# A change to a kernel

A Trainium2 kernel in Tile. Each change is traced through the code before it is run; then its result is given, and at the end why.

## The inputs

From the reference program:

~~~python
D_MODEL = 1024
BATCH = 1
SEQ = 1024
DEPTH = 2
N_EVEN = (DEPTH + 1) // 2
N_ODD = DEPTH // 2
EPS = 1e-6
DA_HEADS = 4
DA_HEAD_DIM = 64
DA_V_DIM = 2 * DA_HEAD_DIM
DA_QK_WIDTH = DA_HEADS * 2 * DA_HEAD_DIM
DA_V_WIDTH = DA_HEADS * DA_V_DIM
ROPE_THETA = 10000.0
Q_BLOCK = 128
SG_GROUPS = 4
SG_CHUNK = 128
SG_GROUP_DIM = 128
SG_WIDTH = SG_GROUPS * SG_GROUP_DIM
AB_IN_WIDTH = 2 * DA_QK_WIDTH + DA_V_WIDTH + 2 * SG_WIDTH
AB_OUT_WIDTH = DA_V_WIDTH + SG_WIDTH
CONV_INNER = D_MODEL
CONV_WIDTH = 31
FFN_HIDDEN = 2816
FFN_CONV_WIDTH = 3
kernel_name = "hybrid_diffattn_sgmlp_conformer_convffn"
_first_inputs = setup_inputs
_narrow_inputs = setup_inputs
~~~

The reference program's inputs, by name, type and shape:

~~~text
x: float32 [1, 1024, 1024]
norm_mix_g: float32 [2, 1024]
norm_ffn_g: float32 [2, 1024]
ab_w_in: float32 [1, 1024, 2560]
ab_w_out: float32 [1, 1024, 1024]
diff_lq1: float32 [1, 64]
diff_lk1: float32 [1, 64]
diff_lq2: float32 [1, 64]
diff_lk2: float32 [1, 64]
diff_subln_g: float32 [1, 128]
sg_ln_g: float32 [1, 512]
sg_ln_b: float32 [1, 512]
sg_w: float32 [1, 4, 128, 128]
sg_b: float32 [1, 4, 128]
conv_w_in: float32 [1, 1024, 2048]
conv_b_in: float32 [1, 2048]
conv_dw_w: float32 [1, 31, 1024]
conv_dw_b: float32 [1, 1024]
conv_ln_g: float32 [1, 1024]
conv_ln_b: float32 [1, 1024]
conv_w_out: float32 [1, 1024, 1024]
conv_b_out: float32 [1, 1024]
ffn_w_up: float32 [2, 1024, 5632]
ffn_dw_w: float32 [2, 3, 5632]
ffn_dw_b: float32 [2, 5632]
ffn_w_down: float32 [2, 2816, 1024]
final_norm_g: float32 [1024]
~~~

## The kernel

This version passes the check below.

~~~python
from contextlib import ExitStack
import numpy as np
import concourse.bass as bass
import concourse.tile as tile
from concourse import mybir
from concourse._compat import with_exitstack
from concourse.masks import make_identity
F32 = mybir.dt.float32
F32R = mybir.dt.float32r
I32 = mybir.dt.int32
BF16 = mybir.dt.bfloat16
AF = mybir.ActivationFunctionType
ALU = mybir.AluOpType
AX = mybir.AxisListType
PSUM = bass.MemoryType.PSUM
DRAM = bass.MemoryType.DRAM
P = 128
S = 1024
D = 1024
NT = S // P
DT = D // P
CH = 512
NCH = S // CH
TPC = CH // P
EPS = 1e-6
HID = 2816
HT = HID // P
CW = 31
PAD = CW - 1
NEG = -1e30
LAMBDA_INIT = 0.2
ROOT_K = 1.0 / (16 * 1.000313 ** 2)
ROOT_MAGIC = float(0x1FBB4F2E)
COL_ENGINES = ((("act", "dve"),) * 2, (("act", "pool"),) * 2)
DOWN_ENGINES = (("act", "pool"), ("act", "pool"))
PH_ENGINES = (("act", "dve"), ("act", "dve"))
POOL_TAPS = 7
WRAW = 4
WHL = 8
ROWS = 5
PRE0, PRE0_LATE = 6, 2
PRE1, PRE1_LATE = 8, 2
DP = HT // 2
DEPTH = 3
S2 = 5
S4 = 3
YB = 12
@with_exitstack
def trunk_kernel(ctx: ExitStack, tc: tile.TileContext, x, norm_mix_g, norm_ffn_g, ab_w_in, ab_w_out,
                 diff_lq1, diff_lk1, diff_lq2, diff_lk2, diff_subln_g, sg_ln_g, sg_ln_b, sg_w, sg_b,
                 conv_w_in, conv_b_in, conv_dw_w, conv_dw_b, conv_ln_g, conv_ln_b, conv_w_out,
                 conv_b_out, ffn_w_up, ffn_dw_w, ffn_dw_b, ffn_w_down, final_norm_g, rope, out):
    nc = tc.nc
    x_in = x[0]
    out_v = out[0]
    const = ctx.enter_context(tc.tile_pool(name="const", bufs=1))
    big = ctx.enter_context(tc.tile_pool(name="big", bufs=2))
    xpool = ctx.enter_context(tc.tile_pool(name="xpool", bufs=2))
    wraw = ctx.enter_context(tc.tile_pool(name="wraw", bufs=WRAW))
    whl = ctx.enter_context(tc.tile_pool(name="whl", bufs=WHL))
    small = ctx.enter_context(tc.tile_pool(name="small", bufs=3))
    wk = ctx.enter_context(tc.tile_pool(name="wk", bufs=1))
    dram = ctx.enter_context(tc.tile_pool(name="dram", bufs=1, space=DRAM))
    ps2 = ctx.enter_context(tc.tile_pool(name="ps2", bufs=1, space=PSUM))
    ps1 = ctx.enter_context(tc.tile_pool(name="ps1", bufs=2, space=PSUM))
    def bank():
        return ps1.tile([P, 512], F32, tag="pm", name="bank", bufs=4)
    def sbank():
        return ps1.tile([P, 512], F32, tag="pa", name="sbank")
    def bank2():
        return ps2.tile([P, 1024], F32, tag="ps2", name="bank2")
    def s2(shape, dt=F32):
        return wk.tile(shape, dt, tag="s2", name="s2", bufs=S2)
    def s4(shape, dt=F32):
        return wk.tile(shape, dt, tag="s4", name="s4", bufs=S4)
    def run(steps):
        for f in steps:
            f()
    def interleave(main, shadow, start=0.0, end=1.0):
        n, k = len(main), 0
        for i, f in enumerate(main):
            f()
            frac = ((i + 1) / n - start) / (end - start)
            while k < len(shadow) and frac > 0 and k < frac * len(shadow):
                shadow[k]()
                k += 1
        run(shadow[k:])
    def spread(steps, n):
        return [g for f in steps for g in [f] + [lambda: None] * (n - 1)]
    ident = const.tile([P, P], F32, name="ident")
    make_identity(nc, ident)
    identr = const.tile([P, P], F32R, name="identr")
    nc.vector.tensor_copy(out=identr, in_=ident)
    def rows_to_cols(dst, loads):
        n = sum(c for _, c in loads)
        st = wk.tile([P, P], F32, tag="rtc", name="rtc", bufs=2)
        r = 0
        for ap, c in loads:
            nc.sync.dma_start(out=st[r:r + c, :], in_=ap)
            r += c
        ps = sbank()
        nc.tensor.transpose(ps[:, :n], st[:n, :], ident[:n, :n])
        nc.vector.tensor_copy(out=dst, in_=ps[:, :n])
    def split_hi_lo(raw, hl_hi, hl_lo, hi_eng="act", lo_eng="pool"):
        if hi_eng == "act":
            nc.scalar.copy(out=hl_hi, in_=raw)
        else:
            nc.vector.tensor_copy(out=hl_hi, in_=raw)
        eng = nc.gpsimd if lo_eng == "pool" else nc.vector
        eng.tensor_sub(out=hl_lo, in0=raw, in1=hl_hi.bitcast(F32))
    def stream(load, engines=(("act", "pool"), ("act", "pool"))):
        raw = wraw.tile([P, 1024], F32, tag="raw", name="raw")
        load(raw)
        halves = []
        for h in range(2):
            hl = whl.tile([P, 2, 512], F32R, tag="whl", name="hl")
            split_hi_lo(raw[:, h * 512:(h + 1) * 512], hl[:, 0, :], hl[:, 1, :], *engines[h])
            halves.append(hl)
        return halves
    PASSES = ((0, 0), (0, 1), (1, 0))
    def load_gain(ap):
        g = wk.tile([P, D], F32, tag="gain", name="gain", bufs=1)
        nc.sync.dma_start(out=g, in_=ap.partition_broadcast(P))
        return g
    def rstd_of(ss, scale, n, tag, out=None):
        v = [small.tile([P, n], F32, tag=f"{tag}v{i}", name="v") for i in range(2)]
        for vi, k in zip(v, (ROOT_K, 0.25)):
            nc.vector.tensor_scalar(out=vi, in0=ss, scalar1=scale * k, scalar2=EPS * k, op0=ALU.mult, op1=ALU.add)
        y = small.tile([P, n], F32, tag=tag + "y", name="y")
        nc.vector.tensor_scalar(out=y.bitcast(I32), in0=v[0].bitcast(I32), scalar1=0.5, scalar2=ROOT_MAGIC,
                                op0=ALU.mult, op1=ALU.add)
        q = small.tile([P, n], F32, tag=tag + "q", name="q")
        for vi in v:
            nc.vector.reciprocal(out=q, in_=y)
            if n <= 2:
                for k in range(n):
                    nc.vector.scalar_tensor_tensor(out=y[:, k:k + 1], in0=q[:, k:k + 1], scalar=vi[:, k:k + 1],
                                                   in1=y[:, k:k + 1], op0=ALU.mult, op1=ALU.add)
            else:
                nc.vector.tensor_mul(out=q, in0=q, in1=vi)
                nc.vector.tensor_add(out=y, in0=y, in1=q)
        out = y if out is None else out
        nc.vector.reciprocal(out=out, in_=y)
        return out
    def rms_tile(xt, gain, junk, out=None, keep=None):
        ss = small.tile([P, 1], F32, tag="ss", name="ss")
        nc.scalar.activation(out=junk, in_=xt.rearrange("p (j c) -> p j c", c=P), func=AF.Square, accum_out=ss)
        r = rstd_of(ss, 1.0 / D, 1, "n", keep)
        if out is None:
            out = wk.tile([P, D], F32, tag="xn", name="xn", bufs=1)
        nc.vector.scalar_tensor_tensor(out=out, in0=xt, scalar=r, in1=gain, op0=ALU.mult, op1=ALU.mult)
        return out
    def new_big():
        return big.tile([P, 2, DT, CH], F32R, tag="big", name="big")
    def tok(t):
        return slice((t % TPC) * P, (t % TPC + 1) * P)
    def transpose_split(src, dst, t, half_bank=None):
        if half_bank:
            for h in range(2):
                ps = half_bank()
                for k in range(4):
                    d = h * 4 + k
                    nc.tensor.transpose(ps[:, k * P:(k + 1) * P], src[:, d * P:(d + 1) * P], ident)
                psv = ps.rearrange("p (j c) -> p j c", c=P)
                hi = dst[:, 0, h * 4:h * 4 + 4, tok(t)]
                nc.scalar.copy(out=hi, in_=psv)
                nc.vector.tensor_sub(out=dst[:, 1, h * 4:h * 4 + 4, tok(t)], in0=psv, in1=hi.bitcast(F32))
            return
        ps = bank2()
        for d in range(DT):
            nc.tensor.transpose(ps[:, d * P:(d + 1) * P], src[:, d * P:(d + 1) * P], ident)
        psv = ps.rearrange("p (j c) -> p j c", c=P)
        hi = dst[:, 0, :, tok(t)]
        nc.scalar.copy(out=hi, in_=psv)
        nc.vector.tensor_sub(out=dst[:, 1, :, tok(t)], in0=psv, in1=hi.bitcast(F32))
    def norm_steps(c, src, gain_ap, dst, in_place=False, hb=None, keep=None, spill=None):
        def f(t):
            xt = src(t)
            if t % TPC == 0:
                dst["gain"] = load_gain(gain_ap)
                dst[c] = new_big()
            junk = dst[c][:, 0, :, tok(t)]
            if spill is not None:
                nc.sync.dma_start(out=spill[t * P:(t + 1) * P, :], in_=xt)
            xn = rms_tile(xt, dst["gain"], junk, xt if in_place else None, None if keep is None else keep[:, t:t + 1])
            transpose_split(xn, dst[c], t, hb)
        return [lambda t=t: f(t) for t in range(c * TPC, (c + 1) * TPC)]
    delayed = []
    def flush():
        while delayed:
            delayed.pop(0)()
    def col_steps(load, hT, c, fin, early=False):
        units = []
        def f(t):
            if t is None or not units:
                units_of()
            if t is None:
                return
            late = [delayed.pop(0)] if len(delayed) >= DEPTH else []
            mm(t, late)
        def units_of():
            for dp in range(DT // 2):
                units.extend(stream(lambda raw: load(raw, dp), COL_ENGINES[dp % 2]))
        def mm(t, late):
            ps = bank()
            n = 0
            for d in range(DT):
                for sa, sw in PASSES:
                    nc.tensor.matmul(ps, lhsT=hT[c][:, sa, d, tok(t)], rhs=units[d][:, sw, :],
                                     start=(n == 0), stop=(n == 3 * DT - 1))
                    n += 1
            run(late)
            after = fin(ps, t)
            if after:
                delayed.append(after)
        steps = [lambda t=t: f(t) for t in range(c * TPC, (c + 1) * TPC)]
        return [lambda: f(None)] + steps if early else steps
    def plain_cols(w, c0):
        def f(raw, dp):
            nc.sync.dma_start(out=raw.rearrange("p (two c) -> p two c", two=2),
                              in_=w[dp * 256:(dp + 1) * 256, c0:c0 + 512].rearrange("(two p) c -> p two c", p=P))
        return f
    def two_cols(w, c0, c1):
        def f(raw, dp):
            rv = raw.rearrange("p (two c) -> p two c", two=2)
            for i, c in enumerate((c0, c1)):
                nc.sync.dma_start(out=rv[:, :, i * 256:(i + 1) * 256],
                                  in_=w[dp * 256:(dp + 1) * 256, c:c + 256].rearrange("(two p) c -> p two c", p=P))
        return f
    def chan_unit(w, ct):
        hl = stream(lambda raw: nc.sync.dma_start(
            out=raw.rearrange("p (d c) -> p d c", c=P),
            in_=w[:, ct * P:(ct + 1) * P].rearrange("(d p) c -> p d c", p=P)))
        return [h.rearrange("p s (d c) -> p s d c", c=P) for h in hl]
    def chan_mm(hv, hT, ps=None):
        ps = bank() if ps is None else ps
        n = 0
        for d in range(DT):
            for sw, sa in PASSES:
                nc.tensor.matmul(ps, lhsT=hv[d // 4][:, sw, d % 4, :], rhs=hT[:, sa, d, :], start=(n == 0), stop=(n == 3 * DT - 1))
                n += 1
        return ps
    xr = {}
    def xtile(t):
        return xr[t // TPC][:, t % TPC, :]
    og = dram.tile([S, D], F32, name="og")
    vd = dram.tile([S, 512], F32, name="vd")
    kd = dram.tile([P, 8, S], F32, name="kd")
    qd = dram.tile([P, 8, 2, S], F32, name="qd")
    xd = [dram.tile([S, D], F32, name=f"xd{l}") for l in range(2)]
    phd = [dram.tile([P, HT, S], F32, name=f"phd{l}") for l in range(2)]
    rn = [const.tile([P, NT], F32, name=f"rn{l}") for l in range(2)]
    M = ExitStack()
    mp = M.enter_context(tc.tile_pool(name="mix", bufs=1))
    hT0 = {}
    def x_load(t):
        xt = mp.tile([P, D], F32, tag="e", name="xt", bufs=3)
        nc.sync.dma_start(out=xt, in_=x_in[t * P:(t + 1) * P, :])
        return xt
    w_in = ab_w_in[0]
    def v_fin(ps, t):
        vt = s2([P, 512])
        nc.scalar.copy(out=vt, in_=ps)
        nc.sync.dma_start(out=vd[t * P:(t + 1) * P, :], in_=vt)
    def v_steps(c, early=False):
        return col_steps(plain_cols(w_in, 1024), hT0, c, v_fin, early)
    ns, vs = norm_steps(0, x_load, norm_mix_g[0], hT0, True, sbank), v_steps(0, True)
    ns[0]()
    vs[0]()
    for i in range(1, TPC):
        ns[i]()
        vs[i]()
    vs[TPC]()
    def qk_fin(hp):
        def f(ps, t):
            psv = ps.rearrange("p (a m c) -> p a m c", a=2, c=64)
            tab = mp.tile([P, 2, 2, 64], F32, tag="tab", name="tab", bufs=1)
            nc.sync.dma_start(out=tab, in_=rope[t * P:(t + 1) * P])
            t1 = s2([P, 2, 4, 64])
            t2 = s2([P, 2, 4, 64])
            nc.vector.tensor_tensor(out=t1, in0=psv, in1=tab[:, 0].unsqueeze(2).to_broadcast([P, 2, 4, 64]), op=ALU.mult)
            for h in range(2):
                o = slice(h * 32, h * 32 + 32)
                i = slice(32 - h * 32, 64 - h * 32)
                nc.vector.tensor_tensor(out=t2[:, :, :, o], in0=psv[:, :, :, i],
                                        in1=tab[:, 1, :, o].unsqueeze(2).to_broadcast([P, 2, 4, 32]), op=ALU.mult)
            nc.vector.tensor_add(out=t1, in0=t1, in1=t2)
            rq = s4([P, 4, 3, 64], F32R)
            rk = s2([P, 4, 2, 64], F32R)
            for r, a in ((rq, 0), (rk, 1)):
                split_hi_lo(t1[:, a], r[:, :, 0, :], r[:, :, 1, :])
            nc.scalar.copy(out=rq[:, :, 2, :], in_=t1[:, 0])
            def second():
                qab = s4([P, 4, 2, P])
                for g in range(2):
                    pq = bank()
                    for i in range(4):
                        m, b = g * 2 + i // 2, i % 2
                        nc.tensor.transpose(pq[:, i * P:(i + 1) * P].bitcast(F32R), rq[:, m, b:b + 2, :], identr)
                    nc.scalar.copy(out=qab[:, g * 2:g * 2 + 2], in_=pq.rearrange("p (m b c) -> p m b c", b=2, c=P))
                pk = bank()
                for m in range(4):
                    nc.tensor.transpose(pk[:, m * P:(m + 1) * P].bitcast(F32R), rk[:, m, :, :], identr)
                kst = s2([P, 4, P])
                nc.vector.tensor_copy(out=kst, in_=pk.rearrange("p (m c) -> p m c", c=P))
                tsl = slice(t * P, (t + 1) * P)
                msl = slice(hp * 4, hp * 4 + 4)
                nc.sync.dma_start(out=kd[:, msl, tsl], in_=kst)
                for b in range(2):
                    nc.sync.dma_start(out=qd[:, msl, b, tsl], in_=qab[:, :, b, :])
            return second
        return f
    def att_steps(c, h):
        st = {}
        nk = (c + 1) * CH
        def load():
            flush()
            qk = xpool.tile([P, 4096], F32R, tag="x16", name="qk")
            st["k"] = qk[:, 0:2048].rearrange("p (m t) -> p m t", m=2)
            st["q"] = qk[:, 2048:4096].rearrange("p (m b t) -> p m b t", m=2, b=2)
            nc.gpsimd.dma_start(out=st["k"][:, :, :nk], in_=kd[:, 2 * h:2 * h + 2, :nk])
            nc.gpsimd.dma_start(out=st["q"], in_=qd[:, 2 * h:2 * h + 2, :, c * CH:(c + 1) * CH])
            st["v"] = []
            for u in range(c + 1):
                vh = mp.tile([P, TPC, P], F32, tag="vh", name="vh", bufs=2)
                nc.sync.dma_start(out=vh, in_=vd[u * CH:(u + 1) * CH, h * P:(h + 1) * P].rearrange("(t p) e -> p t e", p=P))
                st["v"].append(vh)
            st["o"] = mp.tile([P, TPC, P], F32, tag="o4", name="o4", bufs=1)
            st["ss"] = small.tile([P, TPC], F32, tag="ss4", name="ss4")
        def unit(i):
            if i % TPC == 0:
                load()
            kA, q, v = st["k"], st["q"], st["v"]
            j = i % TPC
            L = (i + 1) * P
            nh = 1 if L <= 512 else 2
            n = L // nh
            es = []
            sm = small.tile([P, 2], F32, tag="sm", name="sm")
            nm = small.tile([P, 2], F32, tag="nm", name="nm")
            sc = None
            for m in range(2):
                if nh == 2 or m == 0:
                    sc = bank2()
                for u in range(nh):
                    o0 = (u if nh == 2 else m) * 512
                    o = sc[:, o0:o0 + n]
                    ksl = slice(u * n, (u + 1) * n)
                    nc.tensor.matmul(o, lhsT=q[:, m, 0, tok(i)], rhs=kA[:, m, ksl], start=True, stop=False)
                    if u == nh - 1:
                        nc.tensor.matmul(o[:, n - P:n], lhsT=identb, rhs=maskb, start=False, stop=False)
                    nc.tensor.matmul(o, lhsT=q[:, m, 1, tok(i)], rhs=kA[:, m, ksl], start=False, stop=True)
                scv = sc.rearrange("p (u c) -> p u c", u=2)[:, :, :n]
                if nh == 2:
                    nc.vector.tensor_reduce(out=nm[:, m:m + 1], in_=scv, axis=AX.XY, op=ALU.max, negate=True)
                elif m == 1:
                    nc.vector.tensor_reduce(out=nm, in_=scv, axis=AX.X, op=ALU.max, negate=True)
                if nh == 2 or m == 1:
                    for mm in ((m,) if nh == 2 else (0, 1)):
                        if nh == 2 or mm == 0:
                            et = mp.tile([P, S], F32, tag="e", name="e", bufs=3)
                        e = et if nh == 2 else et[:, mm * 512:(mm + 1) * 512]
                        nc.scalar.activation(out=e[:, :L].rearrange("p (u c) -> p u c", u=nh),
                                             in_=scv if nh == 2 else scv[:, mm:mm + 1, :], func=AF.Exp,
                                             bias=nm[:, mm:mm + 1], accum_out=sm[:, mm:mm + 1])
                        es.append(e)
            rs = small.tile([P, 2], F32, tag="rs", name="rs")
            nc.vector.reciprocal(out=rs, in_=sm)
            cf = small.tile([P, 1], F32, tag="cf", name="cf")
            nc.vector.scalar_tensor_tensor(out=cf, in0=sm[:, 0:1], scalar=nlam, in1=rs[:, 1:2],
                                           op0=ALU.mult, op1=ALU.mult)
            nc.vector.scalar_tensor_tensor(out=es[0][:, :L], in0=es[1][:, :L], scalar=cf, in1=es[0][:, :L],
                                           op0=ALU.mult, op1=ALU.add)
            aT = mp.tile([P, S], F32, tag="aT", name="aT", bufs=1)
            for u in range(0, i + 1, 4):
                w = min(4, i + 1 - u)
                pt = sbank()
                for k in range(w):
                    nc.tensor.transpose(pt[:, k * P:(k + 1) * P], es[0][:, (u + k) * P:(u + k + 1) * P], ident)
                nc.scalar.copy(out=aT[:, u * P:(u + w) * P], in_=pt[:, :w * P])
            po = sbank()
            for kb in range(i + 1):
                nc.tensor.matmul(po[:, :P], lhsT=aT[:, kb * P:(kb + 1) * P], rhs=v[kb // TPC][:, kb % TPC, :],
                                 start=(kb == 0), stop=(kb == i))
            osl = st["o"][:, j, :]
            nc.vector.tensor_scalar_mul(out=osl, in0=po[:, :P], scalar1=rs[:, 0:1])
            nc.scalar.activation(out=po[:, P:2 * P], in_=osl, func=AF.Square, accum_out=st["ss"][:, j:j + 1])
            if j == TPC - 1:
                r = rstd_of(st["ss"], 1.0 / P, TPC, "o")
                for k in range(TPC):
                    nc.vector.scalar_tensor_tensor(out=st["o"][:, k, :], in0=st["o"][:, k, :], scalar=r[:, k:k + 1],
                                                   in1=g08, op0=ALU.mult, op1=ALU.mult)
                nc.sync.dma_start(out=og[c * CH:(c + 1) * CH, h * P:(h + 1) * P].rearrange("(t p) e -> p t e", p=P),
                                  in_=st["o"])
        return [lambda i=i: unit(i) for i in range(c * TPC, (c + 1) * TPC)]
    def gate_fin(j):
        st = {}
        def f(ps, t):
            if t % TPC == 0:
                lngb = mp.tile([P, 2, 256], F32, tag="lngb", name="lngb", bufs=1)
                nc.sync.dma_start(out=lngb[:, 0, :], in_=sg_ln_g[0, j * 256:(j + 1) * 256].partition_broadcast(P))
                nc.sync.dma_start(out=lngb[:, 1, :], in_=sg_ln_b[0, j * 256:(j + 1) * 256].partition_broadcast(P))
                st["gb"] = lngb
            lngb = st["gb"]
            mv = small.tile([P, 2, 2], F32, tag="mv4", name="mv4", bufs=2)
            uz = s2([P, 512])
            nc.scalar.activation(out=uz, in_=ps, func=AF.Gelu_apprx_tanh)
            zn = uz[:, 256:512]
            for g in range(2):
                bs = small.tile([P, 6], F32, tag="bst", name="bst")
                nc.vector.bn_stats(out=bs, in_=zn[:, g * P:(g + 1) * P])
                nc.vector.bn_aggr(out=mv[:, g, :], in_=bs)
            r = rstd_of(mv[:, :, 1], 1.0, 2, "z")
            for g in range(2):
                zg = zn[:, g * P:(g + 1) * P]
                nc.vector.tensor_scalar(out=zg, in0=zg, scalar1=mv[:, g, 0:1], scalar2=r[:, g:g + 1],
                                        op0=ALU.subtract, op1=ALU.mult)
            nc.vector.tensor_mul(out=zn, in0=zn, in1=lngb[:, 0, :])
            nc.vector.tensor_add(out=zn, in0=zn, in1=lngb[:, 1, :])
            def second():
                pz = bank()
                for g in range(2):
                    nc.tensor.matmul(pz[:, g * P:(g + 1) * P], lhsT=sgwT[:, j * 2 + g, :], rhs=zn[:, g * P:(g + 1) * P],
                                     start=True, stop=True)
                gt = s2([P, 256])
                for g in range(2):
                    nc.vector.scalar_tensor_tensor(out=gt[:, g * P:(g + 1) * P], in0=pz[:, g * P:(g + 1) * P],
                                                   scalar=sgbT[:, j * 2 + g:j * 2 + g + 1], in1=uz[:, g * P:(g + 1) * P],
                                                   op0=ALU.add, op1=ALU.mult)
                nc.sync.dma_start(out=og[t * P:(t + 1) * P, 512 + j * 256:512 + (j + 1) * 256], in_=gt)
            return second
        return f
    def qk_steps(c, hp):
        return col_steps(two_cols(w_in, hp * 256, 512 + hp * 256), hT0, c, qk_fin(hp))
    def gate_steps(c, j):
        return col_steps(two_cols(w_in, 1536 + j * 256, 2048 + j * 256), hT0, c, gate_fin(j))
    ogT = {}
    def og_steps(c):
        def f(t):
            if t % TPC == 0:
                ogT[c] = new_big()
            ot = mp.tile([P, D], F32, tag="e", name="ot", bufs=3)
            nc.sync.dma_start(out=ot, in_=og[t * P:(t + 1) * P, :])
            transpose_split(ot, ogT[c], t)
        return [lambda t=t: f(t) for t in range(c * TPC, (c + 1) * TPC)]
    def out_steps(w, actT, c, prepare, after=None):
        def fin(half):
            def f(ps, t):
                if half == 0 and t % TPC == 0:
                    prepare(c)
                xt = xtile(t)[:, half * 512:(half + 1) * 512]
                nc.vector.tensor_add(out=xt, in0=ps, in1=xt)
                if after:
                    after(xt, half)
            return f
        return [f for half in range(2) for f in col_steps(plain_cols(w, half * 512), actT, c, fin(half))]
    dws, halos = [], []
    def head_steps(l, c, hT, js):
        dw, halo, w_up = dws[l], halos[l], ffn_w_up[l]
        def up(ct):
            ps = chan_mm(chan_unit(w_up, ct), hT[c])
            y = s2([P, CH])
            nc.scalar.activation(out=y, in_=ps, func=AF.Identity, scale=dw[:, 2, ct:ct + 1], bias=dw[:, 3, ct:ct + 1])
            for k in range(2):
                sh = 2 - k
                nc.vector.scalar_tensor_tensor(out=y[:, sh:], in0=ps[:, :CH - sh], scalar=dw[:, k, ct:ct + 1],
                                               in1=y[:, sh:], op0=ALU.mult, op1=ALU.add)
                if c > 0:
                    nc.vector.scalar_tensor_tensor(out=y[:, :sh], in0=halo[:, ct, k:2], scalar=dw[:, k, ct:ct + 1],
                                                   in1=y[:, :sh], op0=ALU.mult, op1=ALU.add)
            if c < NCH - 1:
                nc.vector.tensor_copy(out=halo[:, ct, :], in_=ps[:, CH - 2:])
            return y
        cur = {}
        def up_g(j):
            cur["g"] = yg = up(HT + j)
            nc.scalar.activation(out=yg, in_=yg, func=AF.Silu)
        def up_a(j):
            ya = up(j)
            nc.vector.tensor_tensor(out=ya, in0=ya, in1=cur["g"], op=ALU.mult)
            nc.sync.dma_start(out=phd[l][:, j, c * CH:(c + 1) * CH], in_=ya)
        return [f for j in js for f in (lambda j=j: up_g(j), lambda j=j: up_a(j))]
    def combos(l, hT, up_pool):
        T = {}
        def f(k):
            if k == 0:
                T["gain"] = load_gain(norm_ffn_g[l])
                T["row"] = []
                T[1], T[2] = (xpool.tile([P, 2, 4, CH], F32R, tag="x16", name="t12") for _ in range(2))
                T[3] = up_pool.tile([P, 2, 4, CH], F32R, name="t3")
            xs = []
            for c in range(2):
                t = c * TPC + k
                xt = up_pool.tile([P, D], F32, tag="row", name="xa", bufs=ROWS)
                nc.sync.dma_start(out=xt, in_=xd[l][t * P:(t + 1) * P, :])
                nc.vector.scalar_tensor_tensor(out=xt, in0=xt, scalar=rn[l][:, t:t + 1], in1=T["gain"],
                                               op0=ALU.mult, op1=ALU.mult)
                xs.append(xt)
            xa, xb = xs
            nc.vector.tensor_sub(out=xa[:, :512], in0=xb[:, :512], in1=xa[:, :512])
            nc.gpsimd.tensor_sub(out=xb[:, :512], in0=xb[:, 512:], in1=xb[:, :512])
            nc.vector.tensor_sub(out=xb[:, 512:], in0=xb[:, 512:], in1=xa[:, :512])
            nc.gpsimd.tensor_sub(out=xa[:, 512:], in0=xa[:, 512:], in1=xb[:, 512:])
            for i, src in ((1, xa[:, :512]), (3, xb[:, :512]), (2, xb[:, 512:])):
                turn(src, T[i][:, 0, :, tok(k)], T[i][:, 1, :, tok(k)])
            T["row"].append(xa)
        def turn(src, hi, lo):
            ps = sbank()
            for d in range(4):
                nc.tensor.transpose(ps[:, d * P:(d + 1) * P], src[:, d * P:(d + 1) * P], ident)
            psv = ps.rearrange("p (j c) -> p j c", c=P)
            nc.scalar.copy(out=hi, in_=psv)
            nc.vector.tensor_sub(out=lo, in0=psv, in1=hi.bitcast(F32))
        def last(k):
            turn(T["row"][k][:, 512:], hT[1][:, 0, 0:4, tok(k)], hT[1][:, 1, 0:4, tok(k)])
        return [lambda k=k: f(k) for k in range(TPC)], [lambda k=k: last(k) for k in range(TPC)], T
    def pair_steps(l, hT, T, js, up_pool):
        dw, w_up = dws[l], ffn_w_up[l]
        B = {1: lambda sa, d: hT[0][:, sa, d, :], 2: lambda sa, d: hT[0][:, sa, 4 + d, :],
             3: lambda sa, d: hT[1][:, sa, 4 + d, :], 4: lambda sa, d: hT[1][:, sa, d, :]}
        for n, i in ((5, 1), (6, 2), (7, 3)):
            B[n] = lambda sa, d, i=i: T[i][:, sa, d, :]
        def row():
            r = up_pool.tile([P, S + 2], F32, tag="row", name="row", bufs=ROWS)
            nc.gpsimd.memset(r[:, :2], 0.0)
            return r
        def part(raw, lo_eng):
            hl = whl.tile([P, 2, 512], F32R, tag="whl", name="hl")
            split_hi_lo(raw, hl[:, 0, :], hl[:, 1, :], lo_eng=lo_eng)
            return hl.rearrange("p s (d c) -> p s d c", c=P)
        def product(ps, n, hv, start, stop):
            i = 0
            for d in range(4):
                for sw, sa in PASSES:
                    nc.tensor.matmul(ps, lhsT=hv[:, sw, d, :], rhs=B[n](sa, d), start=(start and i == 0),
                                     stop=(i == 11), skip_group_check=True)
                    i += 1
        def conv(r, ct):
            y = s4([P, S])
            nc.scalar.activation(out=y, in_=r[:, 2:], func=AF.Identity, scale=dw[:, 2, ct:ct + 1], bias=dw[:, 3, ct:ct + 1])
            for k in (1, 0):
                nc.vector.scalar_tensor_tensor(out=y, in0=r[:, k:k + S], scalar=dw[:, k, ct:ct + 1], in1=y,
                                               op0=ALU.mult, op1=ALU.add)
            return y
        def f(j):
            g, v = (wraw.tile([P, 1024], F32, tag="raw", name="raw") for _ in range(2))
            for raw, ct in ((g, HT + j), (v, j)):
                nc.sync.dma_start(out=raw.rearrange("p (d c) -> p d c", c=P),
                                  in_=w_up[:, ct * P:(ct + 1) * P].rearrange("(d p) c -> p d c", p=P))
            g1, g2, v1, v2 = g[:, :512], g[:, 512:], v[:, :512], v[:, 512:]
            s = s2([P, 512])
            a1 = part(g1, "pool")
            nc.vector.tensor_add(out=s, in0=v1, in1=v2)
            a5 = part(s, "dve")
            nc.vector.tensor_sub(out=v1, in0=g1, in1=v1)
            nc.vector.tensor_sub(out=s, in0=s, in1=g1)
            a6 = part(s, "dve")
            nc.gpsimd.tensor_sub(out=s, in0=g2, in1=s)
            a3 = part(s, "pool")
            a7 = part(v1, "pool")
            a2 = part(g2, "pool")
            a4 = part(v2, "pool")
            rg, rv_ = row(), row()
            A, C = bank(), bank()
            product(A, 1, a1, True, False)
            p1 = s2([P, CH])
            nc.scalar.copy(out=p1, in_=A)
            product(C, 5, a5, True, False)
            p5 = s2([P, CH])
            nc.scalar.copy(out=p5, in_=C)
            product(A, 6, a6, False, False)
            u2 = s2([P, CH])
            nc.scalar.copy(out=u2, in_=A)
            product(C, 3, a3, False, True)
            nc.vector.tensor_add(out=rg[:, 2 + CH:], in0=C, in1=u2)
            product(A, 7, a7, False, False)
            nc.vector.tensor_add(out=rv_[:, 2 + CH:], in0=A, in1=p5)
            Bk = bank()
            product(Bk, 2, a2, True, True)
            nc.vector.tensor_add(out=rg[:, 2:2 + CH], in0=Bk, in1=p1)
            yg = conv(rg, HT + j)
            nc.scalar.activation(out=yg, in_=yg, func=AF.Silu)
            product(A, 4, a4, False, True)
            nc.scalar.copy(out=rv_[:, 2:2 + CH], in_=A)
            yv = conv(rv_, j)
            nc.vector.tensor_tensor(out=yv, in0=yv, in1=yg, op=ALU.mult)
            nc.sync.dma_start(out=phd[l][:, j, :], in_=yv)
        return [lambda j=j: f(j) for j in js]
    def down_steps(l, c):
        w_dn = ffn_w_down[l]
        st = {}
        def f(half, dp):
            if dp == 0:
                st["ps"] = [bank() for _ in range(TPC)]
            wd = stream(lambda raw: plain_cols(w_dn, half * 512)(raw, dp), DOWN_ENGINES)
            ph = stream(lambda raw: nc.sync.dma_start(out=raw.rearrange("p (two c) -> p two c", two=2),
                                                      in_=phd[l][:, 2 * dp:2 * dp + 2, c * CH:(c + 1) * CH]), PH_ENGINES)
            if dp == DP - 2:
                st["held"] = (wd, ph)
                return
            held = [(wd, ph)]
            if dp == DP - 1:
                held.insert(0, st["held"])
            for k in range(TPC):
                n, ps = 0, st["ps"][k]
                for wds, phs in held:
                    for i in range(2):
                        for sa, sw in PASSES:
                            nc.tensor.matmul(ps, lhsT=phs[i][:, sa, k * P:(k + 1) * P], rhs=wds[i][:, sw, :],
                                             start=(dp == 0 and n == 0), stop=(dp == DP - 1 and n == 11))
                            n += 1
                if dp == DP - 1:
                    xt = xtile(c * TPC + k)[:, half * 512:(half + 1) * 512]
                    nc.vector.tensor_add(out=xt, in0=ps, in1=xt)
        return [lambda half=half, dp=dp: f(half, dp) for half in range(2) for dp in range(DP)]
    def x_from(src):
        def f(c):
            xr[c] = xpool.tile([P, TPC, D], F32, tag="x16", name="xr")
            nc.sync.dma_start(out=xr[c], in_=src[c * CH:(c + 1) * CH, :].rearrange("(t p) d -> p t d", p=P))
        return f
    maskb = mp.tile([P, P], BF16, name="maskb")
    identb = mp.tile([P, P], BF16, name="identb")
    nc.vector.tensor_copy(out=identb, in_=ident)
    mf = wk.tile([P, P], F32, tag="rtc", name="rtc", bufs=2)
    nc.gpsimd.memset(mf, 0.0)
    nc.gpsimd.affine_select(out=mf, in_=mf, compare_op=ALU.is_ge, fill=NEG, base=0,
                            pattern=[[-1, P]], channel_multiplier=1)
    nc.vector.tensor_copy(out=maskb, in_=mf)
    lv = s2([P, 4, 64])
    for i, ap in enumerate((diff_lq1, diff_lk1, diff_lq2, diff_lk2)):
        nc.sync.dma_start(out=lv[:, i, :], in_=ap[0].partition_broadcast(P))
    lp = s2([P, 2, 64])
    lvv = lv.rearrange("p (a b) c -> p a b c", b=2)
    nc.vector.tensor_tensor(out=lp, in0=lvv[:, :, 0, :], in1=lvv[:, :, 1, :], op=ALU.mult)
    ls = mp.tile([P, 2], F32, name="ls")
    nc.vector.reduce_sum(out=ls, in_=lp, axis=AX.X)
    nc.scalar.activation(out=ls, in_=ls, func=AF.Exp)
    nlam = mp.tile([P, 1], F32, name="nlam")
    nc.vector.tensor_sub(out=nlam, in0=ls[:, 1:2], in1=ls[:, 0:1])
    nc.vector.tensor_scalar_add(out=nlam, in0=nlam, scalar1=-LAMBDA_INIT)
    g08 = mp.tile([P, P], F32, name="g08")
    nc.sync.dma_start(out=g08, in_=diff_subln_g[0].partition_broadcast(P))
    nc.vector.tensor_scalar_mul(out=g08, in0=g08, scalar1=1.0 - LAMBDA_INIT)
    sgwT = mp.tile([P, 4, P], F32, name="sgwT")
    sgbT = mp.tile([P, 4], F32, name="sgbT")
    rows_to_cols(sgbT, [(sg_b[0], 4)])
    for g in range(4):
        st = wk.tile([P, P], F32, tag="rtc", name="rtc", bufs=2)
        nc.sync.dma_start(out=st, in_=sg_w[0, g])
        nc.gpsimd.affine_select(out=st, in_=st, compare_op=ALU.is_ge, fill=0.0, base=0,
                                pattern=[[-1, P]], channel_multiplier=1)
        ps = sbank()
        nc.tensor.transpose(ps[:, :P], st, ident)
        nc.vector.tensor_copy(out=sgwT[:, g, :], in_=ps[:, :P])
    cw = const.tile([P, DT, CW], F32, name="cw")
    cb = const.tile([P, 40], F32, name="cb")
    yhalo = const.tile([P, DT, PAD], F32, name="yhalo")
    nc.gpsimd.memset(yhalo, 0.0)
    for l in range(2):
        dws.append(const.tile([P, 4, 2 * HT], F32, name=f"dw{l}"))
        halos.append(const.tile([P, 2 * HT, 2], F32, name=f"halo{l}"))
    def const_steps():
        rv = lambda ap: ap.rearrange("(c p) -> c p", p=P)
        def taps(c):
            st = wk.tile([CW, P], F32, tag="rtc", name="rtc", bufs=2)
            nc.sync.dma_start(out=st, in_=conv_dw_w[0, :, c * P:(c + 1) * P])
            ps = sbank()
            nc.tensor.transpose(ps[:, :CW], st, ident[:CW, :CW])
            nc.vector.tensor_copy(out=cw[:, c, :], in_=ps[:, :CW])
        steps = [lambda l=l, k=k: rows_to_cols(dws[l][:, k, :], [(rv(ffn_dw_w[l, k] if k < 3 else ffn_dw_b[l]), 2 * HT)])
                 for l in range(2) for k in range(4)]
        steps += [lambda c=c: taps(c) for c in range(DT)]
        return steps + [lambda: rows_to_cols(cb, [(rv(conv_b_in[0]), 16), (rv(conv_dw_b[0]), 8), (rv(conv_ln_g[0]), 8),
                                                  (rv(conv_ln_b[0]), 8)])]
    run(qk_steps(0, 0))
    run(gate_steps(0, 0))
    interleave([f for pair in zip(gate_steps(0, 1), norm_steps(1, x_load, norm_mix_g[0], hT0, True, sbank)) for f in pair],
               const_steps())
    interleave(qk_steps(0, 1) + v_steps(1) + qk_steps(1, 0), [f for h in range(4) for f in att_steps(0, h)] + og_steps(0))
    run(qk_steps(1, 1))
    hF0 = {}
    interleave(out_steps(ab_w_out[0], ogT, 0, x_from(x_in)) +
               norm_steps(0, xtile, norm_ffn_g[0], hF0, hb=sbank, keep=rn[0], spill=xd[0]) +
               gate_steps(1, 0) + gate_steps(1, 1) + head_steps(0, 0, hF0, range(PRE0 - PRE0_LATE)),
               [f for h in range(4) for f in att_steps(1, h)] + [flush] + og_steps(1), 0.0, 0.9)
    run(out_steps(ab_w_out[0], ogT, 1, x_from(x_in)))
    interleave(head_steps(0, 0, hF0, range(PRE0 - PRE0_LATE, PRE0)),
               norm_steps(1, xtile, norm_ffn_g[0], hF0, keep=rn[0], spill=xd[0]), 0.0, 0.3)
    M.close()
    def ffn_rest(l, hT, pre):
        with tc.tile_pool(name=f"up{l}", bufs=1) as up_pool:
            first, last, T = combos(l, hT, up_pool)
            interleave(head_steps(l, 1, hT, range(pre)), first, 0.0, 0.6)
            run(last)
            run(pair_steps(l, hT, T, range(pre, HT), up_pool))
    ffn_rest(0, hF0, PRE0)
    C = ExitStack()
    cp = C.enter_context(tc.tile_pool(name="conv", bufs=1))
    def conv_in_steps(c, hT, ys, wide=False):
        def f(ct):
            wa = chan_unit(conv_w_in[0], ct)
            wg = chan_unit(conv_w_in[0], DT + ct)
            y = cp.tile([P, PAD + CH], F32, tag="yb", name="yb", bufs=YB)
            nc.vector.tensor_copy(out=y[:, :PAD], in_=yhalo[:, ct, :])
            two = bank2() if wide else None
            pa = chan_mm(wa, hT[c], two[:, :512] if wide else None)
            pg = chan_mm(wg, hT[c], two[:, 512:] if wide else None)
            sg = s2([P, CH])
            nc.scalar.activation(out=sg, in_=pg, func=AF.Sigmoid, bias=cb[:, 8 + ct:9 + ct])
            nc.vector.scalar_tensor_tensor(out=y[:, PAD:], in0=pa, scalar=cb[:, ct:ct + 1], in1=sg,
                                           op0=ALU.add, op1=ALU.mult)
            if c < NCH - 1:
                nc.vector.tensor_copy(out=yhalo[:, ct, :], in_=y[:, CH:])
            ys.append(y)
        return [lambda ct=ct: f(ct) for ct in range(DT)]
    def dw_steps(ys):
        st = {}
        def begin(ct):
            y = ys[ct]
            st["acc"] = acc = sbank()
            nc.scalar.activation(out=acc, in_=y[:, PAD:], func=AF.Identity, scale=cw[:, ct, PAD:PAD + 1],
                                 bias=cb[:, 16 + ct:17 + ct])
            st["ap"] = ap = cp.tile([P, CH], F32, tag="ap", name="ap", bufs=1)
            nc.scalar.activation(out=ap, in_=y[:, 0:CH], func=AF.Copy, scale=cw[:, ct, 0:1])
        def pool_tap(ct, k):
            pr = cp.tile([P, CH], F32, tag="pr", name="pr", bufs=2)
            nc.scalar.activation(out=pr, in_=ys[ct][:, k:k + CH], func=AF.Copy, scale=cw[:, ct, k:k + 1])
            nc.gpsimd.tensor_add(out=st["ap"], in0=st["ap"], in1=pr)
        def dve_tap(ct, k):
            nc.vector.scalar_tensor_tensor(out=st["acc"], in0=ys[ct][:, k:k + CH], scalar=cw[:, ct, k:k + 1],
                                           in1=st["acc"], op0=ALU.mult, op1=ALU.add)
        def end(ct):
            nc.vector.tensor_tensor(out=ys[ct][:, PAD:], in0=st["acc"], in1=st["ap"], op=ALU.add)
        steps = []
        for ct in range(DT):
            steps.append(lambda ct=ct: begin(ct))
            ptaps = list(range(1, 1 + POOL_TAPS))
            dtaps = list(range(1 + POOL_TAPS, PAD))
            while dtaps or ptaps:
                if ptaps:
                    steps.append(lambda ct=ct, k=ptaps.pop(0): pool_tap(ct, k))
                for _ in range(4):
                    if dtaps:
                        steps.append(lambda ct=ct, k=dtaps.pop(0): dve_tap(ct, k))
            steps.append(lambda ct=ct: end(ct))
        return steps
    def ln_steps(c, ys, acT):
        def f(t):
            if t % TPC == 0:
                acT[c] = new_big()
            ps = bank2()
            bs = small.tile([P, 2, 6], F32, tag="cst2", name="cst2")
            for ct in range(DT):
                nc.tensor.transpose(ps[:, ct * P:(ct + 1) * P], ys[ct][:, PAD + (t % TPC) * P:PAD + (t % TPC + 1) * P], ident)
            for half in range(2):
                nc.vector.bn_stats(out=bs[:, half, :], in_=ps[:, half * 512:(half + 1) * 512])
            mv = small.tile([P, 2], F32, tag="mv", name="mv")
            nc.vector.bn_aggr(out=mv, in_=bs)
            r = rstd_of(mv[:, 1:2], 1.0, 1, "c")
            nb = small.tile([P, 1], F32, tag="nb", name="nb")
            nc.vector.scalar_tensor_tensor(out=nb, in0=mv[:, 0:1], scalar=-1.0, in1=r, op0=ALU.mult, op1=ALU.mult)
            yn = cp.tile([P, D], F32, tag="yn", name="yn", bufs=1)
            nc.scalar.activation(out=yn, in_=ps, func=AF.Identity, scale=r, bias=nb)
            for half in range(2):
                pt = sbank()
                sl = cp.tile([P, 512], F32, tag="sl", name="sl", bufs=1)
                for k in range(4):
                    ct = half * 4 + k
                    nc.tensor.transpose(pt[:, k * P:(k + 1) * P], yn[:, ct * P:(ct + 1) * P], ident)
                for k in range(4):
                    ct = half * 4 + k
                    nc.scalar.activation(out=sl[:, k * P:(k + 1) * P], in_=pt[:, k * P:(k + 1) * P], func=AF.Silu,
                                         scale=cb[:, 24 + ct:25 + ct], bias=cb[:, 32 + ct:33 + ct])
                hs = slice(half * 4, half * 4 + 4)
                split_hi_lo(sl.rearrange("p (c k) -> p c k", k=P), acT[c][:, 0, hs, tok(t)], acT[c][:, 1, hs, tok(t)],
                            lo_eng="dve")
        return [lambda t=t: f(t) for t in range(c * TPC, (c + 1) * TPC)]
    def out_bias(c):
        st = {}
        def f(xt, half):
            if half not in st:
                st[half] = s2([P, 512])
                nc.sync.dma_start(out=st[half], in_=conv_b_out[0, half * 512:(half + 1) * 512].partition_broadcast(P))
            nc.gpsimd.tensor_add(out=xt, in0=xt, in1=st[half])
        return f
    hC, hF1, acT = {}, {}, {}
    ys = [[], []]
    for c in range(NCH):
        x_from(xd[0])(c)
    run(down_steps(0, 0))
    d1 = down_steps(0, 1)
    interleave(d1[:4], norm_steps(0, xtile, norm_mix_g[1], hC, hb=sbank), 0.0, 1.0)
    d1, ci = d1[4:], conv_in_steps(0, hC, ys[0], True)
    run([ci[0], d1[0], ci[1], d1[1]])
    interleave([f for pair in zip(ci[2:], d1[2:8]) for f in pair] + d1[8:], dw_steps(ys[0]), 0.0, 1.0)
    ci = conv_in_steps(1, hC, ys[1])
    run([f for pair in zip(norm_steps(1, xtile, norm_mix_g[1], hC, hb=sbank), ln_steps(0, ys[0], acT)) for f in pair])
    run(ci[:4])
    dws1 = dw_steps(ys[1])
    interleave(out_steps(conv_w_out[0], acT, 0, lambda c: None, out_bias(0)) + ci[4:], dws1[:len(dws1) // 2], 0.0, 1.0)
    interleave(norm_steps(0, xtile, norm_ffn_g[1], hF1, keep=rn[1], spill=xd[1]) +
               head_steps(1, 0, hF1, range(PRE1 - PRE1_LATE)),
               dws1[len(dws1) // 2:] + spread(ln_steps(1, ys[1], acT), 16), 0.0, 0.9)
    run(out_steps(conv_w_out[0], acT, 1, lambda c: None, out_bias(1)))
    interleave(head_steps(1, 0, hF1, range(PRE1 - PRE1_LATE, PRE1)),
               norm_steps(1, xtile, norm_ffn_g[1], hF1, keep=rn[1], spill=xd[1]), 0.0, 0.3)
    C.close()
    ffn_rest(1, hF1, PRE1)
    for c in range(NCH):
        x_from(xd[1])(c)
    def final_steps(c):
        st = {}
        def f(t):
            if t % TPC == 0:
                st["g"] = load_gain(final_norm_g)
            xt = xtile(t)
            junk = wk.tile([P, D], F32, tag="xn", name="xn", bufs=1)
            ss = small.tile([P, 2], F32, tag="sm", name="ss2")
            for h in range(2):
                hs = slice(h * 512, (h + 1) * 512)
                nc.scalar.activation(out=junk[:, hs], in_=xt[:, hs], func=AF.Square, accum_out=ss[:, h:h + 1])
            nc.vector.tensor_add(out=ss[:, 0:1], in0=ss[:, 0:1], in1=ss[:, 1:2])
            halves = [slice(h * 512, (h + 1) * 512) for h in range(2)]
            g = st["g"]
            late = c * TPC + TPC - t
            for h, hs in enumerate(halves):
                if late > 1 or h == 1:
                    eng = nc.vector if late == 1 or (late == 2 and h == 1) else nc.gpsimd
                    eng.tensor_mul(out=xt[:, hs], in0=xt[:, hs], in1=g[:, hs])
            r = rstd_of(ss[:, 0:1], 1.0 / D, 1, "n")
            for h, hs in enumerate(halves):
                if late > 1 or h == 1:
                    nc.scalar.activation(out=xt[:, hs], in_=xt[:, hs], func=AF.Copy, scale=r)
                else:
                    nc.vector.scalar_tensor_tensor(out=xt[:, hs], in0=xt[:, hs], scalar=r, in1=g[:, hs],
                                                   op0=ALU.mult, op1=ALU.mult)
                nc.sync.dma_start(out=out_v[t * P:(t + 1) * P, hs], in_=xt[:, hs])
        return [lambda t=t: f(t) for t in range(c * TPC, (c + 1) * TPC)]
    run(down_steps(1, 0))
    interleave(down_steps(1, 1), final_steps(0), 0.0, 0.5)
    run(final_steps(1))
_INS = ["x", "norm_mix_g", "norm_ffn_g", "ab_w_in", "ab_w_out", "diff_lq1", "diff_lk1", "diff_lq2", "diff_lk2",
        "diff_subln_g", "sg_ln_g", "sg_ln_b", "sg_w", "sg_b", "conv_w_in", "conv_b_in", "conv_dw_w", "conv_dw_b",
        "conv_ln_g", "conv_ln_b", "conv_w_out", "conv_b_out", "ffn_w_up", "ffn_dw_w", "ffn_dw_b", "ffn_w_down",
        "final_norm_g"]
def rope_tables():
    f = np.float32
    inv = (f(1.0) / (f(10000.0) ** (np.arange(0, 64, 2, dtype=f) / f(64)))).astype(f)
    ang = (np.arange(S, dtype=f)[:, None] * inv[None, :]).astype(f)
    c, s = np.cos(ang).astype(f), np.sin(ang).astype(f)
    cs = np.stack([np.concatenate([c, c], -1), np.concatenate([-s, s], -1)], 1)
    return np.ascontiguousarray(np.stack([cs * f(0.125), cs], 2)).astype(f)
def kernel(**inputs):
    import concourse.bacc as bacc
    from concourse.bass_utils import run_bass_kernel_spmd
    nc = bacc.Bacc("TRN2", target_bir_lowering=False, num_devices=1, dynamic_dma_scratch_size=2048)
    arrays, args = {}, []
    for name in _INS:
        a = np.ascontiguousarray(inputs[name])
        arrays[f"in_{name}"] = a
        args.append(nc.dram_tensor(f"in_{name}", a.shape, mybir.dt.from_np(a.dtype), kind="ExternalInput").ap())
    tab = rope_tables()
    arrays["rope_tab"] = tab
    args.append(nc.dram_tensor("rope_tab", tab.shape, F32, kind="ExternalInput").ap())
    args.append(nc.dram_tensor("out_0", (1, S, D), F32, kind="ExternalOutput").ap())
    with tile.TileContext(nc, schedule_with_timeline_sim=True) as tc:
        trunk_kernel(tc, *args)
    r = run_bass_kernel_spmd(nc, [arrays], core_ids=[0])
    return r.results[0]["out_0"]
~~~

## The check

Each version is built for the chip and then run in the instruction-level simulator with its race detector on. The run must end, and the outputs must be finite and agree with the reference within bounds. A version can fail by a data race, a semaphore race, a deadlock, NaN or inf, wrong values, a read of memory that it has not written, or a refusal by the build. The simulator fills memory that was never written with NaN and refuses most reads of bytes that still belong to an earlier tile. Tile gives a tile its slot at its first write; tiles of one tag take their slots in the order in which the code first writes them, while other ready work may be reordered; a deadlock over slots is found when the kernel is built. The race detector takes semaphore waits and drains, with what follows from them, as order. Queue order serves between TensorE's matmuls and transposes, except in the row-tile case below; on another engine it does not order a compute instruction's write after an earlier compute instruction's read, whatever the distance. It also counts as data races, when nothing orders them, two engines on one PSUM bank and 32-partition quadrant, reads included; two matmuls from different row tiles of one tiling mode into one bank and quadrant; and two Pool instructions in which different Q7 cores both read or both write the same 16 partitions, the cores being counted from each operand's start partition. A wait on an engine's compute instruction covers its earlier compute instructions. Most reads of SBUF or PSUM bytes last written under another tensor's name are refused, padding included.

## Change 1, to the kernel above

~~~diff
--- before.py
+++ after.py
@@ -61,14 +61,21 @@
     small = ctx.enter_context(tc.tile_pool(name="small", bufs=3))
     wk = ctx.enter_context(tc.tile_pool(name="wk", bufs=1))
     dram = ctx.enter_context(tc.tile_pool(name="dram", bufs=1, space=DRAM))
-    ps2 = ctx.enter_context(tc.tile_pool(name="ps2", bufs=1, space=PSUM))
-    ps1 = ctx.enter_context(tc.tile_pool(name="ps1", bufs=2, space=PSUM))
+    psp = {}
+    def open_psum(wide):
+        if psp:
+            psp["ctx"].close()
+        psp["ctx"] = ExitStack()
+        for name, n in (("ps2", wide), ("pa", 2), ("pm", 6 - 2 * wide)):
+            psp[name] = psp["ctx"].enter_context(tc.tile_pool(name=f"{name}{wide}", bufs=n, space=PSUM))
+    open_psum(2)
+    ctx.callback(lambda: psp["ctx"].close())
     def bank():
-        return ps1.tile([P, 512], F32, tag="pm", name="bank", bufs=4)
+        return psp["pm"].tile([P, 512], F32, tag="pm", name="bank")
     def sbank():
-        return ps1.tile([P, 512], F32, tag="pa", name="sbank")
+        return psp["pa"].tile([P, 512], F32, tag="pa", name="sbank")
     def bank2():
-        return ps2.tile([P, 1024], F32, tag="ps2", name="bank2")
+        return psp["ps2"].tile([P, 1024], F32, tag="ps2", name="bank2")
     def s2(shape, dt=F32):
         return wk.tile(shape, dt, tag="s2", name="s2", bufs=S2)
     def s4(shape, dt=F32):
@@ -676,8 +683,8 @@
     run(gate_steps(0, 0))
     interleave([f for pair in zip(gate_steps(0, 1), norm_steps(1, x_load, norm_mix_g[0], hT0, True, sbank)) for f in pair],
                const_steps())
-    interleave(qk_steps(0, 1) + v_steps(1) + qk_steps(1, 0), [f for h in range(4) for f in att_steps(0, h)] + og_steps(0))
-    run(qk_steps(1, 1))
+    interleave(qk_steps(0, 1) + v_steps(1) + qk_steps(1, 0) + qk_steps(1, 1),
+               [f for h in range(4) for f in att_steps(0, h)] + og_steps(0), 0.0, 0.85)
     hF0 = {}
     interleave(out_steps(ab_w_out[0], ogT, 0, x_from(x_in)) +
                norm_steps(0, xtile, norm_ffn_g[0], hF0, hb=sbank, keep=rn[0], spill=xd[0]) +
@@ -687,6 +694,7 @@
     interleave(head_steps(0, 0, hF0, range(PRE0 - PRE0_LATE, PRE0)),
                norm_steps(1, xtile, norm_ffn_g[0], hF0, keep=rn[0], spill=xd[0]), 0.0, 0.3)
     M.close()
+    open_psum(1)
     def ffn_rest(l, hT, pre):
         with tc.tile_pool(name=f"up{l}", bufs=1) as up_pool:
             first, last, T = combos(l, hT, up_pool)
~~~

### Trace

1. The diff by hunk.
 - Hunk 1: pools `ps2` and `ps1` become three pools reopened by `open_psum(wide)`. With `wide=2`, `ps2` has 2 tiles of [P,1024], `pa` has 2 and `pm` has 6-4=2. `bank()` loses its `bufs=4`; `sbank()` and `bank2()` take the new pools.
 - Hunk 2: `qk_steps(1, 1)` moves into the main list of the interleave with `att_steps(0, h)` and `og_steps(0)`, whose end becomes 0.85.
 - Hunk 3: `open_psum(1)` after `M.close()`, giving `ps2` 1 tile, `pa` 2, `pm` 4.

2. PSUM space. A [P,512] F32 tile is 2 KiB, one bank; a [P,1024] tile is two. For `wide=2`: 2·2 + 2 + 2 = 8 banks. For `wide=1`: 2 + 2 + 4 = 8 banks. The Trainium skill's page on PSUM gives 8 banks per partition, so both fit exactly. The old set is closed before the new one opens. Space closes.

3. Who needs several `pm` tiles at once in the first phase? `mm` opens `ps = bank()`, issues 24 matmuls, then `run(late)`, then `fin(ps, t)`. So in code order the late closure's banks come between the first write of `ps` and its readers. For qk the late closure is `second()`: `pq` for g=0, `pq` for g=1, then `pk`. The tag order of `pm` in such a step is ps, pq(0), pq(1), pk. Two slots must carry this. Question: can pq(0)'s slot be reused for pq(1) while `ps` keeps the other one?

4. pq(0) is released by `nc.scalar.copy(out=qab[:, g * 2:g * 2 + 2], ...)`. That copy is the first write of `qab = s4([P, 4, 2, P])`, so it needs an `s4` slot, and S4 = 3. The other `s4` users here are `rq = s4([P, 4, 3, 64], F32R)`, one per token tile, held until its own `second()` has transposed it.

5. First trips by hand, `run(qk_steps(0, 0))`, c=0, t=0..3. `v_fin` returns None, so `delayed` is empty at the start.
 - t=0: len(delayed)=0, no late. ps0 is written; fin writes t1, t2, rq0, rk0; `delayed` = [second0].
 - t=1: length 1, no late. rq1 takes a second s4 slot; `delayed` has 2.
 - t=2: length 2, no late. rq2 takes the third s4 slot; `delayed` has 3.
 - t=3: length 3 >= DEPTH = 3, so late = [second0]. ps3 is written, then second0 runs before fin(ps3).

6. State as second0 begins. `s4`: rq0, rq1, rq2, all three slots taken. `pm`: ps0..ps2 have been read by their fins and are free; ps3 holds one slot. pq(0) gets the other. Its transposes read rq0 for m=0,1. The copy to `qab` must wait for an s4 slot.

7. What frees an s4 slot? rq1 and rq2 are last read by second1 and second2, whose `pm` tiles come later in tag order. rq0's last readers are the g=1 transposes, m = 2,3, `nc.tensor.transpose(pq[:, i * P:(i + 1) * P].bitcast(F32R), rq[:, m, b:b + 2, :], identr)`, and they write pq(1). pq(1) needs a `pm` slot, and those are ps3 and pq(0). pq(0) is waiting for `qab`. So that side is a cycle, unless ps3 can be released early.

8. Can ps3 be released first, by hoisting fin(ps3)? Its readers are `nc.vector.tensor_tensor(out=t1, in0=psv, ...)` and the two that write `t2` from `psv`. t1 and t2 are tiles of tag `s2`. In code order `kst = s2([P, 4, P])` of second0 comes before them, and tiles of one tag are first written in code order. `kst` is first written by `tensor_copy(out=kst, in_=pk...)`, and pk follows pq(1) in tag `pm`. So ps3 waits for t1, t1 for kst, kst for pk, pk for pq(1), and pq(1) for ps3 or pq(0). Every exit is closed, whichever free slot the allocator would choose.

9. Does the same count agree with the passing code? There `bufs=4`: ps3, pq(0), pq(1) and pk all fit. The g=1 transposes can run without the copy to `qab`, rq0 is released, `qab` gets its slot, and the chain goes on. `s2` at t=3 holds rk0, rk1, rk2, so two of five slots remain and `kst` fits. The passing version therefore relied on at least three `pm` slots, and the new phase has two.

10. Could s4 have spare room at that point? `s4` is otherwise used only in `conv` of `pair_steps`, much later. Nothing of that tag is created before rq0. The three slots are full by count, not by timing: rq3 comes after qab in order and changes nothing.

11. Gate path: `second()` there uses one `pz` beside ps, so two slots suffice, with no s4 tile. `chan_mm` uses one bank. `down_steps` holds `st["ps"] = [bank() for _ in range(TPC)]`, four banks, and `pair_steps` holds A, C and Bk; both run after `open_psum(1)` with 4. These close.

12. Hunk 2. The main list has 16 steps, the shadow 20. Head 2 of attention is shadow index 8, which needs frac > 0.4, that is (i+1)/16 > 0.34, so i+1 = 6; `qk_steps(0, 1)` is done after 4, and `load()` begins with `flush()`, so the `kd` and `qd` writes for heads 2 and 3 precede the reads in code. `qk_steps(1, 1)` only reads hT0[1], written before. No ordering fault.

13. Hunk 3. Are closures with the old phase's tiles still pending at `open_psum(1)`? `gate_steps(1, 1)` ends at main step 20 of 28. The flush is shadow index 16 of 21, run when (i+1)/28/0.9 > 0.762, at i+1 = 20, right after the last gate step. `delayed` is empty afterwards. It closes.

14. Weighing. The only fault found is the slot cycle at t=3 of the first `qk_steps(0, 0)`: pq(0) waits for an s4 slot, held by rq0 until pq(1), which waits for a pm slot held by pq(0) and by ps3, and ps3 waits through the `s2` order behind pk. It follows from counts alone and holds on every schedule, so the build should find a deadlock over slots before anything is simulated.

Verdict before the run: it deadlocks (chance of passing: 4 in 100).

### Result

The version deadlocked.

~~~text
DeadlockException: Deadlock detected!
Tile lngb_1052 (needed by I-1053, InstDMACopy from kernel.py::408) is waiting for a slot of tag 'lngb' (without tag= or offset=, a tile's tag is its name) of pool 'mix' (bufs=1); all of that tag's slots are held by lngb_745.
Tile vh_2158 (needed by I-2159, InstDMACopy from kernel.py::333) is waiting for a slot of tag 'vh' (without tag= or offset=, a tile's tag is its name) of pool 'mix' (bufs=2); all of that tag's slots are held by vh_1597, vh_1865.
Tile tab_1542 (needed by I-1543, InstDMACopy from kernel.py::285) is waiting for a slot of tag 'tab' (without tag= or offset=, a tile's tag is its name) of pool 'mix' (bufs=1); all of that tag's slots are held by tab_646.
Tile bank_630 (needed by I-631, InstMatmult from kernel.py::306) is waiting for a slot of tag 'pm' of pool 'pm2' (bufs=2); all of that tag's slots are held by bank_598, bank_624.
Tile s4_623 (needed by I-629, InstTensorCopy from kernel.py::307) is waiting for a slot of tag 's4' (without tag= or offset=, a tile's tag is its name) of pool 'wk' (bufs=3); all of that tag's slots are held by s4_511, s4_551, s4_591.
Tile hl_987 (needed by I-988, InstTensorCopy from kernel.py::113) is waiting for a slot of tag 'whl' of pool 'whl' (bufs=8); all of that tag's slots are held by hl_664, hl_667, hl_673, hl_676, hl_682, hl_685, hl_691, hl_694.
Tile raw_1474 (needed by I-1475, InstDMACopy from kernel.py::234) is waiting for a slot of tag 'raw' (without tag= or offset=, a tile's tag is its name) of pool 'wraw' (bufs=4); all of that tag's slots are held by raw_1002, raw_1011, raw_984, raw_993.
Tile gain_5605 (needed by I-5606, InstDMACopy from kernel.py::130) is waiting for a slot of tag 'gain' (without tag= or offset=, a tile's tag is its name) of pool 'wk' (bufs=1); all of that tag's slots are held by gain_3754.
If the tiles on a line above must be live at the same time, raise bufs= for their tag or give some of them another tag.
[cut]
~~~

## Trying a fix

Steps 5 to 8 found this fault. s4_623 is qab, blocked by s4_511, s4_551 and s4_591, which are rq0 to rq2; bank_630 is pq(1), blocked by bank_598, which is ps3, and bank_624, which is pq(0). One delayed closure fewer leaves qab a slot.

~~~diff
--- before.py
+++ after.py
@@ -42,5 +42,5 @@
 PRE1, PRE1_LATE = 8, 2
 DP = HT // 2
-DEPTH = 3
+DEPTH = 2
 S2 = 5
 S4 = 3
~~~

At most two rq tiles now wait, so qab takes the third s4 slot. Its copy frees pq(0), then pq(1) and pk follow through the one pm slot beside ps. The next rq takes the slot of the rq just transposed, and s2 holds fewer waiting tiles. No space total grows, and the two wide PSUM tiles stay. The flushes still precede the attention reads. The remaining risk is a later fault of the reopened PSUM pools that the deadlock hid. Chance of passing: 88 in 100.

The patched version passed the check.

The pass confirms that with two closures pending the wide PSUM phase builds and runs in the simulator; the patched version was not run on a chip. It does not test the `s2` leg of step 8 alone. The patch cures the fault and keeps every hunk, but gives up one step of delay for the gate closures too. Calling `run(late)` before `ps = bank()` in `mm` is another place to mend, untried.

## Why change 1 failed

The check text decides the case: a slot is given at first write, and tiles of one tag are first written in code order. Before the change, `bufs=4` for tag `pm` protected these lines, since pq(1) could be written while ps3 and pq(0) were held, and `DEPTH = 3` with `S4 = 3` did no harm.

On a chip. The build stops while the instructions are being ordered, so no program exists and nothing reaches a chip.

The trace in hindsight. The forecast was right, and for the real cause. Steps 7 and 8 decided it: the s4/pm cycle, then the exit through `s2` closed by `kst`. The message bears out the first. No printed line of it names `s2`; tab_646, the table of t=3, still held, fits the second.

Step 9 counts three `pm` slots as what the passing version relied on. That holds with three closures pending; the patched version passes with two slots, because `qab` finds an s4 slot.

Step 11 is false in "so two slots suffice, with no s4 tile" as a clearance of the gate path. In the failing version `gate_steps(0, 0)` would start with three qk closures still in `delayed`, and at t=0 it would run second1, which writes two pq banks, pk and the s4 tile `qab`.

Step 12 is false in "`qk_steps(1, 1)` only reads hT0[1]". Its closures also write `kd` and `qd`, at tokens from 512 on, while `att_steps(0, h)` reads below 512, so the conclusion stands.

The passing run of the patched version showed no second fault.

To carry over. When a change cuts the buffers of a tag used by delayed closures, walk the first step where a closure runs between a tile's write and its readers. Count the slots of every tag the closure crosses, including tags whose first-write order puts the reader's output behind the closure's own tiles. Count also how many closures may be pending, since their inputs hold slots that the running closure needs.
